# A change to a kernel

A Trainium2 kernel in raw Bass. Each change is traced through the code before it is run; then its result is given, and at the end why.

## The inputs

From the reference program:

~~~python
D_MODEL = 1024
BATCH = 1
SEQ = 1024
DEPTH = 1
DEC_BATCH = 8
DEC_SEQ = 8
PAST_LEN = 8192
PAGE_SIZE = 128
HEAD_DIM = 64
N_RET_HEADS = 8
N_ATT_HEADS = 8
RET_WIDTH = N_RET_HEADS * HEAD_DIM
ATT_WIDTH = N_ATT_HEADS * HEAD_DIM
MIX_WIDTH = RET_WIDTH + ATT_WIDTH
W_IN_COLS = 4 * RET_WIDTH + 3 * ATT_WIDTH
RET_CHUNK = 128
DIL_PATTERNS = ((128, 1), (512, 4), (2048, 16))
MAX_WINDOW = 2048
ATT_BLOCK = 128
N_BUCKETS = 32
MAX_DISTANCE = 2048
ROPE_BASE = 10000.0
D_FF = -(-8 * D_MODEL // (3 * 256)) * 256
NORM_EPS = 1e-6
GN_EPS = 1e-5
kernel_name = 'hymba_retention_dilated_swa_decoder_step'
_drawn_inputs = setup_inputs
def setup_inputs(seed: int = 0) -> dict:
    key = jax.random.key(seed)
    ks = jax.random.split(key, 20)
    f32 = jnp.float32
    L = min(MAX_WINDOW, PAST_LEN)
    nrm = lambda k, shape, s: jax.random.normal(k, shape, f32) * s
    gain = lambda k, shape: 1.0 + 0.05 * jax.random.normal(k, shape, f32)
    return {
        'x_prompt': nrm(ks[0], (BATCH, SEQ, D_MODEL), 1.0),
        'x_sample': nrm(ks[1], (DEC_BATCH, DEC_SEQ, D_MODEL), 1.0),
        'state_ret': nrm(ks[2], (DEPTH, DEC_BATCH, N_RET_HEADS, HEAD_DIM, HEAD_DIM), 1.0),
        'cache_k_win': nrm(ks[3], (DEPTH, DEC_BATCH, L, N_ATT_HEADS, HEAD_DIM), 1.0),
        'cache_v_win': nrm(ks[4], (DEPTH, DEC_BATCH, L, N_ATT_HEADS, HEAD_DIM), 1.0),
        'rel_bias': nrm(ks[5], (N_BUCKETS, N_ATT_HEADS), 0.5),
        'w_in': nrm(ks[6], (DEPTH, D_MODEL, W_IN_COLS), D_MODEL ** -0.5),
        'g_ret': gain(ks[7], (DEPTH, N_RET_HEADS, HEAD_DIM)),
        'w_out': nrm(ks[8], (DEPTH, MIX_WIDTH, D_MODEL), MIX_WIDTH ** -0.5),
        'g_pre_mix': gain(ks[9], (DEPTH, D_MODEL)),
        'g_post_mix': gain(ks[10], (DEPTH, D_MODEL)),
        'g_pre_ffn': gain(ks[11], (DEPTH, D_MODEL)),
        'g_post_ffn': gain(ks[12], (DEPTH, D_MODEL)),
        'w_gu': nrm(ks[13], (DEPTH, D_MODEL, 2 * D_FF), D_MODEL ** -0.5),
        'w_down': nrm(ks[14], (DEPTH, D_FF, D_MODEL), D_FF ** -0.5),
    }
def setup_inputs(seed=0):
    import zlib
    import numpy as np
    out = dict(_drawn_inputs(seed))
    spreads = {}
    factors = {}
    for name, (base, spread) in spreads.items():
        noise = np.random.default_rng([zlib.crc32(name.encode()), seed]).standard_normal(out[name].shape)
        drawn = base * np.exp(spread * noise) if base else spread * noise
        out[name] = __import__('jax').numpy.asarray(drawn.astype(out[name].dtype))
    for name, factor in factors.items():
        out[name] = (out[name] * factor).astype(out[name].dtype)
    return out
~~~

## The kernel

This version passes the check below. Parts that the changes do not touch are left out, as marked.

~~~python
import numpy as np
from contextlib import ExitStack
import concourse.bass as bass
from concourse import mybir
F32 = mybir.dt.float32
F32R = mybir.dt.float32r
ALU = mybir.AluOpType
ACT = mybir.ActivationFunctionType
AXX = mybir.AxisListType.X
D_MODEL, SEQ, DEC_B, DEC_T, PAST = 1024, 1024, 8, 8, 8192
HD, NH, NPAIR = 64, 8, 4
WID = NH * HD
# ... lines 13 to 15 left out
NS = DEC_B * DEC_T
NTOK = SEQ + NS
KT = D_MODEL // 128
PT = SEQ // 128
TT = PT + 1
# ... lines 21 to 23 left out
WIDE, REST, STILES = 8, 1536, 11
# ... lines 25 to 42 left out
def shape_constants():
# ... lines 44 to 54 left out
    lg = np.log1p(-np.exp2(-5.0 - np.arange(NH))).astype(f64)
# ... lines 56 to 69 left out
    c["c_bmask"] = (n[:, None] // DEC_T == np.arange(DEC_B)[None]).astype(np.float32)
# ... lines 71 to 81 left out
    c["c_whose"] = np.repeat(np.eye(3, dtype=np.float32), N_BUCKETS + 1, 0)
    return {k: np.ascontiguousarray(v) for k, v in c.items()}
def copy_windows(eng, A, kept, row, n):
    flat = lambda name: A[name][0].rearrange("b l h d -> b (l h d)")
    for new, old in (("ks_sample", "cache_k_win"), ("vs_sample", "cache_v_win")):
        eng.dma_start(flat(new)[:, bass.ds(row * WID, n * WID)],
# ... lines 88 to 93 stand in the diff
    return t + 2
def known(t, value):
    return isinstance(t, int) and t == value
TAB_ROWS = 128
ORDER = (2, 0, 1, 3, 4, 5, 6)
ROTATED, GATED, SCALED = (1, 2), 3, 4
RING_Z = 4
class RetentionInputs:
    NAMES = (("gain_q", "c_gain_q"), ("gain_k", "c_gain_k"), ("mask", "c_mask"), ("mask_s", "c_mask_s"),
             ("final", "c_final"), ("last_s", "c_last_s"), ("chunk_s", "c_chunk_s"), ("bmask", "c_bmask"))
    def __init__(self, nc, ctx, A):
        sb = lambda n, s: ctx.enter_context(nc.sbuf_tensor(n, s, F32))
        self.A, self.base = A, nc.sbuf_base
        self.zr = [sb(f"zr{t}", [128, 4, NH, HD]) for t in range(2)]
# ... lines 108 to 121 left out
def in_projection(nc, A, z, h_hi, h_lo, ident, kept, tab_row, tab, ret):
    GROUPS = ZC // WID
    HK = KT // 2
# ... lines 125 to 131 left out
    with ExitStack() as ctx:
        sb = lambda n, s, d=F32: ctx.enter_context(nc.sbuf_tensor(n, s, d))
        ps = lambda n, s: ctx.enter_context(nc.psum_tensor(n, s, F32))
        sem = lambda n: nc.alloc_semaphore("p1_" + n)
        w_raw = sb("w_raw", [128, 2, HK, WID])
        w_hi, w_lo = sb("w_hi", [128, 2, KT, WID], F32R), sb("w_lo", [128, 2, KT, WID], F32R)
# ... lines 138 to 140 left out
        rel, dist = sb("rel_row", [N_BUCKETS + 1, NH]), sb("dist_row", [N_BUCKETS + 1, TABW])
        row = sb("row", [NH, TABW])
        THIRD = TABW // 3
        g_rows, gT = sb("g_rows", [KT, 128]), sb("gT", [128, KT])
# ... lines 145 to 147 left out
        part, turned_part = sb("part", [128, 2, NH, HD]), sb("turned_part", [128, 2, NH, HD])
        t_ps = [ps(f"t_ps{i}", [128, HK, 128]) for i in range(2)]
# ... lines 150 to 169 left out
        with nc.Block() as block:
            @block.sync
            def _(sp):
# ... lines 173 to 187 left out
                sp.dma_start(ident[:, :], A["c_ident"]).then_inc(i_landed, 16)
# ... lines 189 to 225 left out
                sp.wait_ge(tab_stored, 16 * NH)
            @block.gpsimd
            def _(pool):
# ... lines 229 to 263 left out
            def _(act):
# ... lines 265 to 268 left out
                def split_weights(k, q):
# ... lines 270 to 272 left out
                    act.copy(w_hi[:, k % 2, HK * q:HK * q + HK, :], w_raw[:, q]).then_inc(w_hi_ready, 1)
# ... lines 274 to 301 left out
                for t in range(TT):
                    n = tile_rows(t)
                    for q in range(2):
                        act.wait_ge(hg_ready, 2 * t + q + 1)
                        act.copy(h_hi[:, HK * q:HK * q + HK, high_at(t)], hg[:, q, :, 0:n]).then_inc(hi_ready, 1)
# ... lines 307 to 324 left out
            def _(dve):
# ... lines 326 to 338 left out
                def rotate(k, t):
# ... lines 340 to 353 left out
                    for a, b in ((0, 32), (32, 0)):
                        mm = dve.scalar_tensor_tensor(turned_part[o, n % 2, :, a:a + 32], x[:, :, b:b + 32], rstd,
                                                      ret.rope[o, t, 1, a:a + 32].unsqueeze(1).broadcast_to([rows, NH, 32]),
# ... lines 357 to 360 left out
                dve.tensor_copy(gT[:, :], t_ps[1][:, 0, 0:KT]).then_inc(g_ready, 1)
                dve.wait_ge(g_ready, 1)
                for t in range(TT):
                    n = tile_rows(t)
                    for q in range(2):
# ... lines 366 to 368 left out
                        dve.tensor_tensor(hg[:, q, :, 0:n], t_ps[q][:, :, 0:n],
# ... lines 370 to 382 left out
                for n in range(3):
                    dve.wait_ge(row_done, n + 1)
                    dve.tensor_copy(row[:, n * THIRD:(n + 1) * THIRD], row_ps[0:NH, n, 0:THIRD]).then_inc(row_ready, 1)
# ... lines 386 to 395 left out
            def _(pe):
                def turn(t):
                    n = tile_rows(t)
                    pe.wait_ge(x_landed[t % 2], 16 * (t // 2 + 1))
                    for q in range(2):
                        if t >= 1:
                            pe.wait_ge(hg_ready, 2 * t + q - 1)
                        for k in range(HK):
                            col = (HK * q + k) * 128
                            mm = pe.transpose(t_ps[q][:, k, 0:n], xt[t % 2][own(t), col:col + 128], ident[own(t), own(t)])
                        mm.then_inc(turned, 1)
                def project(c, par, t):
                    if not isinstance(c, int) or c > 0 or t >= 3:
                        pe.wait_ge(z_evac, TT * c + t - 2)
                    terms = ((h_hi, w_hi), (h_hi, w_lo), (h_lo, w_hi))[:3 if t < PT else 2]
                    first, last = (0, 0), (KT - 1, len(terms) - 1)
                    for k in range(KT):
# ... lines 413 to 416 left out
                def first_pass(t, n):
                    x, w = ((h_hi, w_hi), (h_lo, w_hi), (h_hi, w_lo))[n]
                    for k in range(KT):
# ... lines 420 to 423 left out
                        mm = pe.matmul(z_ps[t][:, :], x[:, k, t * 128:t * 128 + 128], w[:, 0, k, :],
                                       start=(k, n) == (0, 0), stop=(k, n) == (KT - 1, 2))
# ... lines 426 to 429 left out
                pe.transpose(t_ps[1][:, 0, 0:KT], g_rows[:, :], ident[0:KT, 0:KT]).then_inc(g_turned, 1)
# ... lines 431 to 443 left out
                for n in range(3):
                    pe.matmul(row_ps[0:NH, n, 0:THIRD], rel[:, :], dist[:, n * THIRD:(n + 1) * THIRD],
                              start=True, stop=True).then_inc(row_done, 1)
                with pe.Fori(0, (GROUPS - 1) // 2) as i:
                    for par in (1, 0):
                        c = 2 * i + 2 - par
# ... lines 450 to 455 stand in the diff
    K, KEYS = N_BUCKETS + 1, STILES * 128
    rows = staticmethod(lambda g: 66 if g == 2 else 99)
    def __init__(self, nc, ctx, A, tab, bias_p, bias_s):
        sb = lambda n, s, d=F32: ctx.enter_context(nc.sbuf_tensor(n, s, d))
        sem = lambda n: nc.alloc_semaphore("p0_" + n)
        self.A, self.tab, self.bias_p, self.bias_s = A, tab, bias_p, bias_s
        self.rel = sb("rel", [3 * self.K, NH])
# ... lines 463 to 465 left out
        self.ps = ctx.enter_context(nc.psum_tensor("table_ps", [128, 512], F32))
# ... lines 467 to 475 left out
    def load_bias(self, eng):
        for h in range(NH):
            eng.dma_start(self.bias_p[:, h, :], bass.AP(tensor=self.tab.tensor, offset=h * TAB_ROWS * TABW + 127,
                                                        ap=[[TABW - 1, 128], [1, SEQ]])).then_inc(self.bias_landed, 16)
    def finish(self, sp):
        sp.wait_ge(self.bias_landed, 16 * NH)
# ... lines 482 to 494 left out
    def build_samples(self, eng, copy, n, bank):
        eng.wait_ge(self.bias_done, n + 1)
        w = min(512, self.KEYS - 512 * n)
        copy(self.bias_s[:, 512 * n:512 * n + w], bank[:, 0:w]).then_inc(self.bias_ready, 1)
    def sample_products(self, pe, n, bank):
# ... lines 500 to 503 left out
        for g in range(3):
            k = self.rows(g)
            mm = pe.matmul(bank[:, 0:w], self.rel_t[0:k, g].rearrange("n p c r t -> n (p c r t)"),
                           self.dist_s[0:k, g, 512 * n:512 * n + w], start=(g == 0), stop=(g == 2))
        mm.then_inc(self.bias_done, 1)
def retention(nc, A, z, mix, ident, ret, state_p, tab, bias_p, bias_s, kept_on, stored, sout_ready, ahead):
    with ExitStack() as ctx:
        sb = lambda n, s, d=F32: ctx.enter_context(nc.sbuf_tensor(n, s, d))
        ps = lambda n, s: ctx.enter_context(nc.psum_tensor(n, s, F32))
        sem = lambda n: nc.alloc_semaphore("p2_" + n)
        ret.zr += [sb(f"zr{t}", [128, 4, NH, HD]) for t in range(2, TT)]
# ... lines 515 to 520 left out
        kd = sb("kd", [NS, NH, HD])
        oc, sq = sb("oc", [128, 2, NH, HD]), sb("sq", [128, NH, HD])
        stat, mhalf = sb("stat2", [128, TT, 5, NH]), sb("mhalf2", [128, NH])
        mixr, S_out, S_last = kept_on
        S_in = sb("S_in", [128, DEC_B, NPAIR, 128])
        qdm = sb("qdm", [128, NPAIR, DEC_B * NS])
        vm = nc.alloc_sbuf_tensor_at("vm", [NS, DEC_B, WID], F32, offset=ret.base)
        qk_ps = [ps(f"qk_ps{i}", [128, NPAIR, 128]) for i in range(2)]
        in_ps = [ps(f"in_ps{i}", [128, NPAIR, 128]) for i in range(2)]
        o_ps = [ps(f"o_ps{i}", [128, NH, HD]) for i in range(2)]
        su_ps = ps("su_ps", [128, NPAIR, 128])
        (state_landed, qk_turned, qkT_ready, inner_done, inT_ready, update_done, S_ready, last_ready, o_done, sum_ready,
         mean_ready, oc_ready, sq_ready, square_sum_ready, var_ready, rstd_ready, on_ready, mix_ready, cleared, qd_ready,
         kd_ready, vm_ready) = map(
            sem, ("state_landed", "qk_turned", "qkT_ready", "inner_done", "inT_ready", "update_done", "S_ready", "last_ready",
                  "o_done", "sum_ready", "mean_ready", "oc_ready", "sq_ready", "square_sum_ready", "var_ready", "rstd_ready",
                  "on_ready", "mix_ready", "cleared", "qd_ready", "kd_ready", "vm_ready"))
        *mix_stored, state_stored = stored
        sample_ps = (su_ps, *in_ps, o_ps[1])
        SAMPLE = PT
        tables = DistanceTables(nc, ctx, A, tab, bias_p, bias_s)
        table_ps = (tables.ps, *(bank.rearrange("c p n -> c (p n)") for bank in qk_ps))
        def head(t, a, h, n=1):
            return zr[t][0:tile_rows(t), a, h:h + n, :].rearrange("t h d -> t (h d)")
# ... lines 545 to 551 left out
        with nc.Block() as block:
            @block.sync
            def _(sp):
# ... lines 555 to 578 left out
            def _(pool):
# ... lines 580 to 601 left out
            def _(act):
# ... lines 603 to 609 left out
                def square(t):
                    rows = tile_rows(t)
                    act.wait_ge(oc_ready, t + 1)
# ... lines 613 to 625 left out
            def _(dve):
# ... lines 627 to 636 left out
                def sample_queries():
# ... lines 638 to 641 left out
                    dve.tensor_copy(own, qT[:, SAMPLE % 2, :, 0:NS].rearrange("p a (b t) -> p a b t", b=DEC_B)).then_inc(qd_ready, 1)
# ... lines 643 to 658 left out
                def centre(t):
                    rows = tile_rows(t)
                    dve.wait_ge(o_done, t + 1)
                    dve.tensor_reduce(stat[0:rows, t, 0, :], o_ps[t % 2][0:rows], AXX, ALU.add).then_inc(sum_ready, 1)
# ... lines 663 to 667 left out
                    dve.tensor_tensor(oc[0:rows, t % 2], o_ps[t % 2][0:rows], spread(stat[0:rows, t, 1, :], [rows, NH, HD]),
                                      ALU.add).then_inc(oc_ready, 1)
# ... lines 670 to 702 left out
                one_sequence(dve, slice(0, DEC_B // 2 + 1))
# ... lines 704 to 720 left out
            def _(pe):
                def turn(t):
# ... lines 723 to 726 left out
                    for g in range(2):
                        for p in range(NPAIR):
                            mm = pe.transpose(qk_ps[g][:, p, 0:rows], head(t, g, 2 * p, 2), ident[0:rows, 0:rows])
# ... lines 730 to 741 left out
                def update(t):
                    if t:
                        pe.wait_ge(S_ready, t)
                    for p in range(NPAIR):
                        mm = pe.matmul(su_ps[:, p, :], head(t, 1, 2 * p, 2), head(t, 2, 2 * p, 2), start=True, stop=True)
                    mm.then_inc(update_done, 1)
                def output(t):
                    pe.wait_ge(inT_ready, t + 1)
                    if t >= 2:
                        pe.wait_ge(oc_ready, t - 1)
                    for p in range(NPAIR):
                        if t:
                            pe.matmul(o_ps[t % 2][:, 2 * p:2 * p + 2, :].rearrange("t h d -> t (h d)"), qT[:, t % 2, p, :], S[:, t % 2, p, :],
                                      start=True, stop=False)
                        for r in range(2):
                            mm = pe.matmul(o_ps[t % 2][:, 2 * p + r, :], inT[:, r, p, :], head(t, 2, 2 * p + r),
# ... lines 758 to 774 left out
                pe.wait_ge(oc_ready, SAMPLE - 1)
                for p in range(NPAIR):
                    for b in range(DEC_B):
                        pe.matmul(o_ps[0][0:NS, 2 * p:2 * p + 2, :].rearrange("t h d -> t (h d)"),
                                  qdm[:, p, b * NS:b * NS + NS], S_in[:, b, p, :], start=(b == 0), stop=False)
                    for r in range(2):
                        mm = pe.matmul(o_ps[0][0:NS, 2 * p + r, :], inT[0:NS, r, p, 0:NS], head(SAMPLE, 2, 2 * p + r),
# ... lines 782 to 785 left out
                pe.wait_ge(last_ready, 2)
                pe.wait_ge(oc_ready, PT)
                for p in range(NPAIR):
                    for r in range(2):
                        mm = pe.matmul(by_sequence(p, r), kd[:, 2 * p + r, :], vm[:, :, HD * (2 * p + r):HD * (2 * p + r + 1)],
                                       start=True, stop=True)
                    mm.then_inc(update_done, 1)
# ... lines 793 to 798 stand in the diff
        eng.dma_start(dst[:, :, :], rows[:, :, bass.ds((4 + n) * WID + p * 128, 128)]).then_inc(qk_landed, 16)
class Region:
    def __init__(self, nc, lo, hi):
        self.nc, self.next, self.hi = nc, lo, hi
    def __call__(self, name, shape, dtype=F32):
        here = self.next
        self.next += 4 * int(np.prod(shape[1:]))
        assert self.next <= self.hi, name
        return self.nc.alloc_sbuf_tensor_at(name, shape, dtype, offset=here)
def prompt_attention(nc, A, z, mix_t, bias, ident, q_n, k_n, qk_landed, clear, ahead, second_keys, spare, retained, state_s, S_out, sout_ready):
    UNITS, LAST = NPAIR * PT, NPAIR * PT - 1
    RING, PER_PAIR = 3, 28
# ... lines 811 to 818 left out
    on_act = lambda n: n % RING == RING - 1
    act_count = lambda n: (n + 1) // RING
    dve_count = lambda n: n + 1 - (n + 1) // RING
    with ExitStack() as ctx:
        sb = lambda n, s, d=F32: ctx.enter_context(nc.sbuf_tensor(n, s, d))
        ps = lambda n, s: ctx.enter_context(nc.psum_tensor(n, s, F32))
# ... lines 825 to 827 left out
        v_n = sb("v_n", [128, 2, PT, 128])
        qT, kT = sb("qT", [128, SEQ]), sb("kT", [128, SEQ])
        P_T = sb("P_T", [128, 2, 2, PT, 256])
        least, total, share = (sb(n, [128, UNITS, 2]) for n in ("least", "total", "share"))
        ones = spare("ones", [128, HD])
        S_ps = [ps(f"S_ps{r}", [128, SEQ]) for r in range(2)]
        T_ps = [ps(f"T_ps{i}", [128, 4, 128]) for i in range(RING)]
        O_ps = ps("O_ps", [128, 2, 256])
        v_landed = [sem(f"v_landed{i}") for i in range(2)]
        (act_evac, dve_evac, ones_set, S_done, E_ready, P_ready, T_done, share_ready, diag_ready, rep_ready,
         V_done, O_ready, O_stored) = map(
            sem, ("act_evac", "dve_evac", "ones_set", "S_done", "E_ready", "P_ready", "T_done", "share_ready",
                  "diag_ready", "rep_ready", "V_done", "O_ready", "O_stored"))
        with nc.Block() as block:
            @block.sync
            def _(sp):
                rows = z[0:SEQ, :].rearrange("(t p) c -> p t c", p=128)
                def load_values(p):
                    if p >= 2:
                        sp.wait_ge(V_done, 4 * (p - 1))
                    sp.dma_start(v_n[:, p % 2], rows[:, :, 6 * WID + p * 128:6 * WID + p * 128 + 128]).then_inc(v_landed[p % 2], 16)
# ... lines 849 to 869 left out
            def _(pool):
                pool.memset(ones[:, :], 1.0).then_inc(ones_set, 1)
                clear(pool)
                for g in range(UNITS):
# ... lines 874 to 876 left out
                    for r in range(2):
                        pool.tensor_scalar(diag[:, g % 2, r], ident[:, :], share[:, g, r:r + 1], None,
                                           ALU.mult).then_inc(diag_ready, 1)
            @block.scalar
            def _(act):
                def exp(g, r):
                    n = (tile(g) + 1) * 128
                    act.wait_ge(E_ready, 2 * g + r + 1)
                    act.activation(S[:, g % 2, r, 0:n], S[:, g % 2, r, 0:n], ACT.Exp, bias=least[:, g, r:r + 1], scale=-1.0,
                                   accum_out=total[:, g, r:r + 1]).then_inc(P_ready, 1)
                def evacuate(g):
                    for r in range(2):
                        for i in range(parts(g)):
                            if on_act(turn_at(g, r, i)):
# ... lines 891 to 894 left out
                                act.copy(P_T[:, g // 2 % 2, r, 4 * i:4 * i + top, 128 * (g % 2):128 * (g % 2) + 128],
                                         T_ps[n % RING][:, 0:top, :]).then_inc(act_evac, 1)
# ... lines 897 to 925 left out
            def _(dve):
                def scores(g, r):
# ... lines 928 to 931 left out
                    dve.tensor_tensor_reduce(S[:, g % 2, r, 0:n], S_ps[r][:, 0:n], bias[:, h, SEQ - n:SEQ], -1.0, 3e38,
                                             ALU.add, ALU.min, accum_out=least[:, g, r:r + 1]).then_inc(E_ready, 1)
                def evacuate(g):
                    for r in range(2):
                        for i in range(parts(g)):
                            if not on_act(turn_at(g, r, i)):
# ... lines 938 to 941 left out
                                dve.tensor_copy(P_T[:, g // 2 % 2, r, 4 * i:4 * i + top, 128 * (g % 2):128 * (g % 2) + 128],
                                                T_ps[n % RING][:, 0:top, :]).then_inc(dve_evac, 1)
                def prepare(p):
                    for i in range(4):
                        if not on_act(prep_at(p, i)):
# ... lines 947 to 950 left out
                            src = T_ps[n % RING][:].rearrange("c t n -> c (t n)")
# ... lines 952 to 977 left out
            def _(pe):
                def free(n):
                    if n >= RING and on_act(n - RING):
                        pe.wait_ge(act_evac, act_count(n - RING))
                    elif n >= RING:
                        pe.wait_ge(dve_evac, dve_count(n - RING))
                def prepare(p):
                    pe.wait_ge(qk_landed, 32 * p + 32)
                    for i in range(4):
                        n = prep_at(p, i)
                        free(n)
                        for t in range(4):
                            mm = pe.transpose(T_ps[n % RING][:, t, :], (q_n, k_n)[i // 2][:, 4 * (i % 2) + t, :], ident[:, :])
                        mm.then_inc(T_done, 1)
                def scores(g):
# ... lines 993 to 996 left out
                    if g:
                        pe.wait_ge(E_ready, 2 * g)
                    for k in range(0, n, 512):
                        m = min(n, k + 512)
                        for r in range(2):
                            d = slice(HD * r, HD * r + HD)
                            mm = pe.matmul(S_ps[r][:, k:m], qT[d, q0:q0 + 128], kT[d, k:m], start=True, stop=True)
                    mm.then_inc(S_done, 1)
                def turn(g):
                    for r in range(2):
                        pe.wait_ge(P_ready, 2 * g + r + 1)
                        for i in range(parts(g)):
                            n = turn_at(g, r, i)
                            free(n)
                            for k in range(4 * i, min(tile(g) + 1, 4 * i + 4)):
                                mm = pe.transpose(T_ps[n % RING][:, k % 4, :], S[:, g % 2, r, k * 128:k * 128 + 128], ident[:, :])
                            mm.then_inc(T_done, 1)
                def values(b):
# ... lines 1015 to 1026 left out
                    for k in range(last + 1):
                        c = 128 if k == last else 0
                        for r in range(2):
                            mm = pe.matmul(O_ps[HD * r:HD * r + HD, 0, c:256], v_n[:, p % 2, k, HD * r:HD * r + HD],
# ... lines 1031 to 1034 left out
                scores(0)
                for g in range(UNITS):
                    if g < LAST:
                        scores(g + 1)
                    if g >= 2 and g % 2 == 0:
                        values(g // 2 - 1)
                    turn(g)
# ... lines 1042 to 1047 stand in the diff
    eng.dma_start(K[:, par, WIDE:WIDE + 2, :].rearrange("p j c -> p (j c)"), rest(rows)).then_inc(landed[par], 16)
    eng.dma_start(K[0:DEC_T, par, STILES - 1, :], z[SEQ + b * DEC_T:SEQ + b * DEC_T + DEC_T, 5 * WID:6 * WID]).then_inc(landed[par], 16)
def load_values(eng, A, z, V, landed, b):
    rows, dst = window(A["cache_v_win"], b), V[b % 2]
    eng.dma_start(dst[:, 0:WIDE, :].rearrange("p j c -> p (j c)"), wide(rows, 0, WIDE)).then_inc(landed[b % 2], 16)
    eng.dma_start(dst[:, WIDE:WIDE + 2, :].rearrange("p j c -> p (j c)"), rest(rows)).then_inc(landed[b % 2], 16)
    eng.dma_start(dst[0:DEC_T, STILES - 1, :], z[SEQ + b * DEC_T:SEQ + b * DEC_T + DEC_T, 6 * WID:7 * WID]).then_inc(landed[b % 2], 16)
# ... lines 1055 to 1060 left out
def sample_attention(nc, A, z, mix_t, bias_s, ident, K, V_first, q_n, K_landed, V_landed, q_landed, out, w_b):
    RING, GROUPS, EARLY_KEYS = 4, 3, 7
    KEYS = STILES * 128
# ... lines 1064 to 1070 left out
    def prob_at(b, g):
        return PER * (b + 1) - GROUPS + (EARLY_KEYS if b + 1 < DEC_B else 0) + g
# ... lines 1073 to 1075 left out
    with ExitStack() as ctx:
        sb = lambda n, s, d=F32: ctx.enter_context(nc.sbuf_tensor(n, s, d))
        ps = lambda n, s: ctx.enter_context(nc.psum_tensor(n, s, F32))
        sem = lambda n: nc.alloc_semaphore("p4_" + n)
        V = (V_first, sb("V_second", [128, STILES, WID]))
        KT = sb("KT", [128, 2, NPAIR, KEYS])
        Q = sb("Q", [128, NPAIR, DEC_B, 32])
        E, P_T = sb("E4", [128, KEYS]), sb("P_T4", [128, STILES, 128])
        least, total, share = (sb(n, [128, DEC_B]) for n in ("least4", "total4", "share4"))
        O, O_T = sb("O4", [128, 128]), sb("O_T4", [128, NPAIR, NS])
        T_ps = [ps(f"T4_ps{i}", [128, 4, 128]) for i in range(RING)]
        S_ps = ps("S4_ps", [128, GROUPS * 512])
        O_ps = ps("O_ps4", [128, 4, 128])
        (set_up, q_turned, Q_ready, T_done, act_evac, dve_evac, S_done, E_ready, P_ready, share_ready, V_done, O_ready,
         out_turned, out_ready, stored) = map(
            sem, ("set_up", "q_turned", "Q_ready", "T_done", "act_evac", "dve_evac", "S_done", "E_ready", "P_ready",
                  "share_ready", "V_done", "O_ready", "out_turned", "out_ready", "stored"))
        with nc.Block() as block:
            @block.sync
            def _(sp):
# ... lines 1096 to 1098 left out
                for b in range(2, DEC_B):
# ... lines 1100 to 1104 left out
                sp.wait_ge(T_done, key_at(DEC_B - 2, STILES - 1) + 1)
# ... lines 1106 to 1108 left out
                sp.wait_ge(out_ready, DEC_B)
# ... lines 1110 to 1112 left out
            def _(pool):
# ... lines 1114 to 1116 left out
            def evacuate(eng, copy, evac, b, n, dst):
                eng.wait_ge(T_done, n + 1)
                copy(dst, T_ps[n % RING][:, 0:dst.shape[1], :]).then_inc(evac, 1)
            def keys_out(eng, copy, evac, b, j):
                evacuate(eng, copy, evac, b, key_at(b, j), KT[:, b % 2, :, 128 * j:128 * j + 128])
            def probs_out(eng, copy, evac, b, g):
                eng.wait_ge(V_done, b) if b else None
                evacuate(eng, copy, evac, b, prob_at(b, g), P_T[:, 4 * g:4 * g + len(tiles(g)), :])
            @block.scalar
            def _(act):
                def exp(b):
                    act.wait_ge(E_ready, b + 1)
                    act.activation(E[:, :], E[:, :], ACT.Exp, bias=least[:, b:b + 1], scale=-1.0,
# ... lines 1130 to 1143 left out
                def queries():
                    act.wait_ge(q_turned, 1)
                    act.wait_ge(set_up, 2)
                    for r in range(2):
                        d = slice(HD * r, HD * r + HD)
                        x = act.copy(Q[d, :, :, DEC_T * r:DEC_T * r + DEC_T],
                                     O_ps[d, 2:4, :].rearrange("d x (q b t) -> d (x q) b t", q=2, b=DEC_B))
                    x.then_inc(Q_ready, 1)
                for b in range(DEC_B + 1):
                    for j in range(EARLY_KEYS):
                        if b < DEC_B and on_act(key_at(b, j)):
# ... lines 1155 to 1157 left out
                    for g in range(GROUPS):
                        if b and on_act(prob_at(b - 1, g)):
                            probs_out(act, act.copy, act_evac, b - 1, g)
                    for j in range(EARLY_KEYS, STILES):
                        if b < DEC_B and on_act(key_at(b, j)):
# ... lines 1163 to 1165 left out
                    else:
                        scale(b - 1)
                        if b + 1 < DEC_B:
# ... lines 1169 to 1171 left out
            def _(dve):
                def add_bias(b):
                    dve.wait_ge(S_done, b + 1)
                    if b:
                        dve.wait_ge(T_done, prob_at(b - 1, GROUPS - 1) + 1)
                    dve.tensor_tensor_reduce(E[:, :], S_ps[:, 0:KEYS], bias_s[:, :], -1.0, 3e38, ALU.add, ALU.min,
                                             accum_out=least[:, b:b + 1]).then_inc(E_ready, 1)
# ... lines 1179 to 1181 left out
                for b in range(DEC_B + 1):
                    for j in range(EARLY_KEYS):
                        if b < DEC_B and not on_act(key_at(b, j)):
# ... lines 1185 to 1187 left out
                    for g in range(GROUPS):
                        if b and not on_act(prob_at(b - 1, g)):
                            probs_out(dve, dve.tensor_copy, dve_evac, b - 1, g)
                    for j in range(EARLY_KEYS, STILES):
                        if b < DEC_B and not on_act(key_at(b, j)):
                            keys_out(dve, dve.tensor_copy, dve_evac, b, j)
                    if b < DEC_B:
                        add_bias(b)
            @block.tensor
            def _(pe):
# ... lines 1198 to 1201 left out
                def free(n):
                    if n >= RING and on_act(n - RING):
                        pe.wait_ge(act_evac, act_count(n - RING))
                    elif n >= RING:
                        pe.wait_ge(dve_evac, dve_count(n - RING))
                def turn_keys(b, js):
                    pe.wait_ge(K_landed[b % 2], 48 * (b // 2) + 48)
                    for j in js:
                        n = key_at(b, j)
                        free(n)
                        for p in range(NPAIR):
                            mm = pe.transpose(T_ps[n % RING][:, p, :], K[:, b % 2, j, 128 * p:128 * p + 128], ident[:, :])
                        mm.then_inc(T_done, 1)
                def turn_probs(b):
                    pe.wait_ge(P_ready, b + 1)
                    for g in range(GROUPS):
                        n = prob_at(b, g)
                        free(n)
                        for m, j in enumerate(tiles(g)):
                            mm = pe.transpose(T_ps[n % RING][:, m, :], E[:, 128 * j:128 * j + 128], ident[:, :])
                        mm.then_inc(T_done, 1)
                def turn_queries():
                    pe.wait_ge(q_landed, 16)
                    for p in range(NPAIR):
                        mm = pe.transpose(O_ps[:, 2 + p // 2, NS * (p % 2):NS * (p % 2) + NS], q_n[:, 128 * p:128 * p + 128],
                                          ident[0:NS, 0:NS])
                    mm.then_inc(q_turned, 1)
                def scores(b):
# ... lines 1230 to 1232 left out
                    else:
                        pe.wait_ge(E_ready, b)
                    for g in range(GROUPS):
                        w = keys(g)
                        for p in range(NPAIR):
                            mm = pe.matmul(S_ps[32 * p:32 * p + 32, w], Q[:, p, b, :], KT[:, b % 2, p, w], start=True, stop=True)
                    mm.then_inc(S_done, 1)
                def values(b):
                    copied(prob_at(b, GROUPS - 1))
# ... lines 1242 to 1251 left out
                def turn_out(b):
                    pe.wait_ge(O_ready, b + 1)
                    pe.transpose(O_ps[:, 1, :], O[:, :], ident[:, :]).then_inc(out_turned, 1)
                for b in range(DEC_B + 1):
                    if b < DEC_B:
# ... lines 1257 to 1259 left out
                    if b < DEC_B:
                        turn_keys(b, range(EARLY_KEYS, STILES))
                    if b:
                        values(b - 1)
                    else:
                        turn_queries()
                    if b < DEC_B:
# ... lines 1267 to 1272 stand in the diff
class Layout:
    W_A = BASE
    M_IN = W_A + 2 * HELD * PIECE
    W_B = M_IN + 4 * PIECE
    M_SPLIT = W_B + 2 * HELD * PIECE
    LATE = M_SPLIT + 4 * PIECE
# ... lines 1279 to 1286 left out
    H = GU_FIRST + 4 * PIECE
class OutInputs:
    def __init__(self, nc, A, mix, mix_t):
        at = lambda n, s, o, d=F32: nc.alloc_sbuf_tensor_at(n, s, d, offset=o)
        self.A, self.mix, self.mix_t = A, mix, mix_t
        self.w_hi = (at("wo_hi_a", [128, HELD, D_MODEL], Layout.W_A, F32R), at("wo_hi_b", [128, HELD, D_MODEL], Layout.W_B, F32R))
# ... lines 1293 to 1295 left out
        self.m_n, self.x_n = at("m_n", [128, 2, D_MODEL], Layout.M_IN), at("x_n", [128, 2, D_MODEL], Layout.M_IN + 2 * PIECE)
        self.m_T = self.m_n[:, :, WID:].rearrange("c s (p n) -> c s p n", p=NPAIR)
# ... lines 1298 to 1306 left out
    def load_rows(self, eng, t):
        n = tile_rows(t)
        eng.dma_start(self.m_n[0:n, t % 2, 0:WID], self.mix[t * 128:t * 128 + n, :]).then_inc(self.m_landed[t % 2], 16)
# ... lines 1310 to 1315 left out
    def split(self, pool):
        for k in range(HELD):
            pool.wait_ge(self.w_landed[k], 16)
            pool.tensor_copy(self.w_hi[0][:, k, :], self.w_a[:, k, :]).then_inc(self.split_hi, 1)
            pool.wait_ge(self.split_hi, k + 1)
            pool.tensor_tensor(self.w_lo[0][:, k, :], self.w_a[:, k, :], self.w_hi[0][:, k, :].bitcast(F32),
                               ALU.subtract).then_inc(self.split_lo, 1)
class OutProjection:
    def __init__(self, nc, ctx, A, x_mid, h_hi, h_lo, ident, inputs, w_b):
        at = lambda n, s, o, d=F32: nc.alloc_sbuf_tensor_at(n, s, d, offset=o)
        ps = lambda n, s: ctx.enter_context(nc.psum_tensor(n, s, F32))
        sem = lambda n: nc.alloc_semaphore("p5_" + n)
        self.A, self.x_mid, self.h_hi, self.h_lo, self.ident, self.inputs, self.w_b = A, x_mid, h_hi, h_lo, ident, inputs, w_b
        self.m_hi = at("m_hi", [128, 2, KT, 128], Layout.M_SPLIT, F32R)
        self.m_lo = at("m_lo", [128, 2, KT, 128], Layout.M_SPLIT + 2 * PIECE, F32R)
        late = lambda n, s, i: at(n, s, Layout.LATE + i * PIECE)
        self.y, self.xm, self.xn = late("y5", [128, D_MODEL], 0), late("xm", [128, 2, D_MODEL], 1), late("xn5", [128, D_MODEL], 3)
        self.hg, self.g_post = late("hg5", [128, 2, KT // 2, 128], 4), late("g_post", [128, D_MODEL], 5)
        self.g_rows, self.gT = at("g_rows5", [KT, 128], Layout.SMALL), at("gT5", [128, KT], Layout.SMALL + 512)
# ... lines 1335 to 1337 left out
        self.m_ps, self.x_ps = ps("m5_ps", [128, KT // 2, 128]), [ps(f"x5_ps{i}", [128, KT // 2, 128]) for i in range(2)]
# ... lines 1339 to 1347 left out
    HK = KT // 2
# ... lines 1349 to 1351 left out
    def sync(self, sp, load_gate_up):
# ... lines 1353 to 1359 left out
        for t in range(2, TT):
            sp.wait_ge(self.m_turned, t - 1)
            self.inputs.load_rows(sp, t)
            sp.wait_ge(self.m_lo_ready, t - 1)
            self.inputs.load_turned(sp, t)
# ... lines 1365 to 1375 left out
    def gpsimd(self, pool):
        pool.memset(self.mhalf[:, :], -0.5).then_inc(self.set_up, 1)
        pool.wait_ge(self.set_up, 1)
        for t in range(TT):
# ... lines 1380 to 1382 left out
            pool.wait_ge(self.inputs.x_landed[t % 2], 16 * (t // 2) + 16)
# ... lines 1384 to 1387 left out
            pool.tensor_tensor(self.xm[:, t % 2, :], self.y[:, :], self.inputs.x_n[:, t % 2, :], ALU.add).then_inc(self.xm_ready, 1)
# ... lines 1389 to 1392 left out
    def low(self, pool, t):
        for q in range(2):
# ... lines 1395 to 1397 left out
            pool.tensor_tensor(self.h_lo[cut], self.hg[:, q, :, 0:n], self.h_hi[cut].bitcast(F32), ALU.subtract).then_inc(self.lo_ready, 1)
    def scalar(self, act, split_gate_up):
# ... lines 1400 to 1408 left out
        for k in range(HELD):
            if k == 1:
                mix_high(0)
            act.wait_ge(self.inputs.w_landed[k], 32)
            act.copy(self.inputs.w_hi[1][:, k, :], self.w_b[:, k, :]).then_inc(self.w_hi_ready, 1)
# ... lines 1414 to 1433 left out
    def high(self, act, t):
        for q in range(2):
            act.wait_ge(self.hg_ready, self.half(t, q))
            n = tile_rows(t)
            act.copy(self.h_hi[:, self.HK * q:self.HK * q + self.HK, t * 128:t * 128 + n],
                     self.hg[:, q, :, 0:n]).then_inc(self.hi_ready, 1)
    def vector(self, dve, split_gate_up):
        def mix_low(t):
            dve.wait_ge(self.m_hi_ready, t + 1)
            for q in range(2):
# ... lines 1444 to 1446 left out
                src = self.inputs.m_T[:, t % 2] if q else self.m_ps[:, :, :]
                x = dve.tensor_tensor(dst, src[:, :, 0:n], self.m_hi[cut][:, :, 0:n].bitcast(F32), ALU.subtract)
            x.then_inc(self.m_lo_ready, 1)
        for k in range(HELD):
# ... lines 1451 to 1453 left out
            dve.tensor_tensor(self.inputs.w_lo[1][:, k, :], self.w_b[:, k, :], self.inputs.w_hi[1][:, k, :].bitcast(F32),
                              ALU.subtract).then_inc(self.w_lo_ready, 1)
        dve.wait_ge(self.g_post_landed, 16)
        for t in range(TT):
            if t < PT:
                mix_low(t + 1)
            if t == 0:
                dve.wait_ge(self.g_turned, 1)
                dve.tensor_copy(self.gT[:, :], self.x_ps[0][:, 0, 0:KT]).then_inc(self.g_ready, 1)
# ... lines 1463 to 1482 left out
    def gain(self, dve, t):
        for q in range(2):
# ... lines 1485 to 1487 left out
            dve.tensor_tensor(self.hg[:, q], self.x_ps[q][:, :, :],
                              spread(self.gT[:, self.HK * q:self.HK * q + self.HK], [128, self.HK, 128]),
                              ALU.mult).then_inc(self.hg_ready, 1)
    def tensor(self, pe):
        def turn_mix(t):
            pe.wait_ge(self.inputs.m_landed[t % 2], 32 * (t // 2) + 32)
            if t >= 1:
                pe.wait_ge(self.m_lo_ready, t)
            for k in range(self.HK):
                mm = pe.transpose(self.m_ps[:, k, :], self.inputs.m_n[:, t % 2, 128 * k:128 * k + 128], self.ident[:, :])
            mm.then_inc(self.m_turned, 1)
        def products(t, c, k):
            w_hi, w_lo = (w[k // HELD][:, k % HELD, c:c + 512] for w in (self.inputs.w_hi, self.inputs.w_lo))
            terms = ((self.m_hi, w_hi), (self.m_hi, w_lo), (self.m_lo, w_hi))[:3 if t < PT else 2]
            for n, (x, w) in enumerate(terms):
                mm = pe.matmul(self.y_ps[t % 2][:, c:c + 512], x[:, t % 2, k, :], w, start=(k, n) == (0, 0),
                               stop=(k, n) == (KT - 1, len(terms) - 1))
            return mm
        def project(t):
# ... lines 1507 to 1509 left out
            for c in range(0, D_MODEL, 512):
                for k in range(KT):
                    mm = products(t, c, k)
            mm.then_inc(self.y_done, 1)
        def project_first():
# ... lines 1515 to 1517 left out
                    products(0, c, k)
            for k in range(HELD, KT):
                pe.wait_ge(self.w_lo_ready, k - HELD + 1)
                for c in range(0, D_MODEL, 512):
                    mm = products(0, c, k)
            mm.then_inc(self.y_done, 1)
# ... lines 1524 to 1529 stand in the diff
                pe.transpose(self.x_ps[0][:, 0, 0:KT], self.g_rows[:, :], self.ident[0:KT, 0:KT]).then_inc(self.g_turned, 1)
                continue
            if t < PT:
                turn_mix(t + 1)
            project(t)
            self.turn(pe, t - 1)
    def turn(self, pe, t):
# ... lines 1537 to 1539 left out
        for q in range(2):
            if t >= 1:
                pe.wait_ge(self.hg_ready, self.half(t - 1, q))
            for k in range(self.HK):
                c = (self.HK * q + k) * 128
                mm = pe.transpose(self.x_ps[q][:, k, :], self.xn[:, c:c + 128], self.ident[:, :])
            mm.then_inc(self.x_turned, 1)
def out_and_ffn(nc, A, z, x_mid, h_hi, h_lo, ident, kept, inputs, w_b):
    HK, SUB, GROUP_D = KT // 2, 2, 2 * TT
    GROUPS = D_FF // (128 * SUB)
# ... lines 1550 to 1560 left out
    with ExitStack() as ctx:
        at = lambda n, s, o, d=F32: nc.alloc_sbuf_tensor_at(n, s, d, offset=o)
        ps = lambda n, s: ctx.enter_context(nc.psum_tensor(n, s, F32))
        out = OutProjection(nc, ctx, A, x_mid, h_hi, h_lo, ident, inputs, w_b)
        sem = lambda n: nc.alloc_semaphore("p6_" + n)
        raw, raw_first = at("raw6", [128, 2, D_MODEL], Layout.RAW), at("raw_first", [128, 2, D_MODEL], Layout.GU_FIRST + 2 * PIECE)
        sub = [KT, 2, 128]
# ... lines 1568 to 1579 left out
        d_ps = [t.rearrange("p k n -> p (k n)") for t in (out.m_ps, *out.x_ps, ps("d_ps", [128, 4, 128]))]
# ... lines 1581 to 1598 left out
        with nc.Block() as block:
            @block.sync
            def _(sp):
# ... lines 1602 to 1644 left out
            def _(pool):
# ... lines 1646 to 1672 left out
                for n, (p_out, s_out) in enumerate((("k_prompt", "ks_sample"), ("v_prompt", "vs_sample"))):
                    cols = slice((5 + n) * WID, (6 + n) * WID)
                    pool.dma_start(A[p_out][0, 0].rearrange("s h d -> s (h d)"), z[0:SEQ, cols]).then_inc(kept, 16)
                    pool.dma_start(A[s_out][0, :, L - DEC_T:L].rearrange("b t h d -> b t (h d)"),
                                   z[SEQ:NTOK, cols].rearrange("(b t) c -> b t c", b=DEC_B)).then_inc(kept, 16)
# ... lines 1678 to 1690 left out
            def _(act):
# ... lines 1692 to 1756 left out
            def _(dve):
# ... lines 1758 to 1813 left out
                for u in range(UNITS):
# ... lines 1815 to 1821 left out
                    if u >= 3:
                        t = 3 * u - 9
                        if u == UNITS - 1:
                            dve.wait_ge(f_ready, UNITS * GROUPS)
                            dve.tensor_tensor(fold[:, :], ident[:, 0:NS], ident[:, NS:128], ALU.add).then_inc(fold_ready, 1)
# ... lines 1827 to 1835 left out
            def _(pe):
# ... lines 1837 to 1911 left out
def hymba_layer(nc, A):
# ... lines 1913 to 1918 left out
    with nc.sbuf_tensor("ident", [128, 128], F32) as ident, ExitStack() as for_retention:
# ... lines 1920 to 1922 left out
        with nc.cleanup_on_exit():
            with nc.sbuf_tensor("h_hi", [128, KT, SEQ + 2 * NS], F32R) as h_hi, \
                 nc.sbuf_tensor("h_lo", [128, KT, SEQ], F32R) as h_lo:
# ... lines 1926 to 1959 left out
        with nc.sbuf_tensor("out_inputs", [128, (Layout.W_B - Layout.W_A) // 4], F32):
# ... lines 1961 to 1963 left out
        h_hi, h_lo = (nc.alloc_sbuf_tensor_at(f"h2_{n}", [128, KT, NTOK], F32R, offset=Layout.H + i * KT * 4 * NTOK)
# ... lines 1965 to 1978 left out
~~~

## The check

Each version is built for the chip and then run in the instruction-level simulator with its race detector on. The run must end, and the outputs must be finite and agree with the reference within bounds. A version can fail by a data race, a semaphore race, a deadlock, NaN or inf, wrong values, a read of memory that it has not written, or a refusal by the build. The simulator fills memory that was never written with NaN and refuses most reads of bytes that still belong to an earlier tile.

## Change 1, to the kernel above

~~~diff
--- before.py
+++ after.py
@@ -88,6 +88,9 @@
                       flat(old)[:, bass.ds(row * WID + DEC_T * WID, n * WID)]).then_inc(kept, 16)
 def tile_rows(t):
     return 128 if t < PT else NS
+def keep_awake(pe, bank, x, w, n):
+    for _ in range(n):
+        pe.matmul(bank, x, w, start=True, stop=True)
 def spread(ap, shape):
     return ap.unsqueeze(2).broadcast_to(shape)
 def by(t):
@@ -450,6 +453,7 @@
                         pe.wait_ge(w_lo_ready, 2 * c + 2)
                         for t in range(TT):
                             project(c, par, t)
+                keep_awake(pe, t_ps[0][:, :, :], h_hi[:, 0, 0:128], w_hi[:, 0, 0, :], 16)
 def diagonal(t4, par):
     return t4[HD * par:HD * par + HD, :, HD * par:HD * par + HD]
 class DistanceTables:
@@ -793,6 +797,8 @@
                 pe.wait_ge(qkT_ready, TT)
                 for n in (1, 2):
                     tables.sample_products(pe, n, table_ps[n])
+                pe.wait_ge(oc_ready, TT)
+                keep_awake(pe, o_ps[0][:, :, :], ident[:, :], head(0, 0, 0, NH), 4)
 def load_pair(eng, z, q_n, k_n, qk_landed, p):
     rows = z[0:SEQ, :].rearrange("(t p) c -> p t c", p=128)
     for n, dst in enumerate((q_n, k_n)):
@@ -1042,6 +1048,7 @@
                     if tile(g) == PT - 2 and pair(g) < NPAIR - 1:
                         prepare(pair(g) + 1)
                 values(UNITS // 2 - 1)
+                keep_awake(pe, T_ps[0][:, :, :], ident[:, :], v_n[:, 0, 0:4, :], 4)
 def load_keys(eng, A, z, K, landed, b):
     rows, par = window(A["cache_k_win"], b), b % 2
     eng.dma_start(K[:, par, 0:WIDE, :].rearrange("p j c -> p (j c)"), wide(rows, 0, WIDE)).then_inc(landed[par], 16)
@@ -1267,6 +1274,8 @@
                         scores(b)
                     if b:
                         turn_out(b - 1)
+                pe.wait_ge(E_ready, DEC_B)
+                keep_awake(pe, S_ps[:, 0:512], ident[:, :], E[:, 0:512], 4)
 BASE = 17024
 PIECE = 4 * D_MODEL
 HELD = KT // 2
@@ -1524,6 +1533,7 @@
         turn_mix(0)
         for t in range(TT):
             if t == 0:
+                keep_awake(pe, self.x_ps[0][:, :, :], self.ident[:, :], self.inputs.m_n[:, 0, 0:512], 2)
                 project_first()
                 turn_mix(1)
                 pe.wait_ge(self.g_landed, 16)
~~~

### Trace

1. Hunks in order.
   - `keep_awake` is a helper: n matmuls with `start=True, stop=True`, no wait and no increment.
   - Phase 1, after the group loop: 16 matmuls into `t_ps[0]` from `h_hi[:, 0, 0:128]` and `w_hi[:, 0, 0, :]`.
   - Retention: wait `oc_ready` >= TT, then 4 matmuls into `o_ps[0]` from `ident` and `head(0, 0, 0, NH)`.
   - Prompt attention: 4 into `T_ps[0]` from `ident` and `v_n[:, 0, 0:4, :]`.
   - Sample attention: wait `E_ready` >= 8, then 4 into `S_ps[:, 0:512]` from `ident` and `E[:, 0:512]`.
   - Output projection, t == 0: 2 into `x_ps[0]` from `ident` and `m_n[:, 0, 0:512]`, between `turn_mix(0)` and `project_first()`.

2. Shapes. `t_ps[0]`, `T_ps[0]` and `x_ps[0]` are 4*128 = 512 fp32; `o_ps[0]` is 8*64 = 512; `S_ps[:, 0:512]` is 512. Each is 2 KiB, one bank. Every moving operand has 512 columns and every stationary 128, and both sides share a dtype (F32R with F32R, F32 with F32). The build has no visible ground for refusal.

3. Phase 1. Is slot 0 of `w_hi` stable? `c = 2 * i + 2 - par` runs 1, 2, 3, 4, 5, 6; the last group, 6, sits in slot 0, and with seven groups no later split follows. `t_ps[0]` was last read by VectorE making `hg` for tile 8, and ScalarE's `h_hi` copy waits for that. The wait ahead of `project` that covers `h_hi` is left out, though using tile 8's `h_hi` needs one. Nothing printed reads `t_ps[0]` afterwards.

4. Retention. `centre(t)` gives one `oc_ready` per tile, so the ninth (t = 8) follows the last read of `o_ps[0]`; `wait_ge(oc_ready, TT)` with TT = 9 covers it. Tile 8's output was issued earlier on this queue, so the wait can be met. `vm` is placed at `ret.base`, which was taken before `zr0` was allocated: 8*512*4 = 16384 bytes over the two 8192-byte tensors `zr0` and `zr1`, partitions 0 to 63. `head(0, 0, 0, NH)` thus reads `vm` bytes under the old name. The earlier `by_sequence` matmul reads `vm` on the same queue, so its writer must already be finished; the wait is in a left-out line. The product is discarded. Whether the simulator objects to the old name remains a small doubt.

5. Prompt attention. `v_n` slot 0 holds pair 2; pair 3 uses slot 1 and there is no pair 4. `T_ps[0]` must be evacuated before `values(15)` can read `P_T`; the waits are in left-out lines. A load placed over `v_n` by `ahead` or `second_keys` cannot be judged from the printed lines.

6. Sample attention. `add_bias(7)` is the last read of `S_ps`, and `E_ready` reaches 8 at its end. ScalarE then rewrites `E` in place. Could the new read meet that write? `turn_probs(7)` waits `P_ready` >= 8 earlier on the PE queue, so the exponential has finished. `add_bias` stops at b = 7. Closed.

7. Output projection. Landed data: `turn_mix(0)` waits `m_landed[0]` >= 32, both loads of slot 0, so the 512 columns are written. `x_ps[0]` is afterwards overwritten by the PE's own gain transpose, in order. The question left is who writes `m_n` slot 0 next.

8. In `sync`, the loop starts at t = 2: `sp.wait_ge(self.m_turned, t - 1)` is a wait for 1, then `self.inputs.load_rows(sp, t)` writes `self.m_n[0:n, t % 2, 0:WID]`: slot 0, columns 0 to 511, all 128 partitions. `m_turned` becomes 1 at the last transpose of `turn_mix(0)`, through `mm.then_inc(self.m_turned, 1)`. The two added matmuls come after that increment and read exactly those bytes. They signal nothing before the load. Before the change the last PE read of these columns was the transpose carrying the increment; now the release is early. The wait on `m_lo_ready` in that loop comes after `load_rows`, so it does not help.

9. Does PE order rescue it? The Trainium skill's TensorE page says matmuls complete in program order, but that places the new ones after the increment, not before the DMA. The architecture page says engines synchronise only through semaphores. For t = 3 the load goes to slot 1, which the new read does not touch. Lines 1353 to 1359 precede the loop and are left out; no printed line shows a wait there for later PE work.

10. Weighing. The PSUM banks close, and the alias in retention is a minor doubt. The `m_n` read against the tile-2 row load is unordered on the printed semaphores. The garbage product is overwritten, so values would stay right; the forecast is a reported data race between the SP load and the PE read.

Verdict before the run: it fails with a data race (chance of passing: 7 in 100).

### Result

The version read memory that it had not written, or went out of bounds.

~~~text
RuntimeError: Attempt to read data for sbuf tensor zr0 (id: 7) accessed memory that's potentially conflicting with
  - vm_1829 (line 531, 
~~~

## Trying a fix

Step 4 found it as a doubt: the added `head(0, 0, 0, NH)` is the refused `zr0` read, over `vm`; the message is cut. The operand must stay live, and `ident` does. `ident` also replaces the `m_n` read of step 8, released too early by `m_turned`.

~~~diff
--- before.py
+++ after.py
@@ -799,5 +799,5 @@
                     tables.sample_products(pe, n, table_ps[n])
                 pe.wait_ge(oc_ready, TT)
-                keep_awake(pe, o_ps[0][:, :, :], ident[:, :], head(0, 0, 0, NH), 4)
+                keep_awake(pe, o_ps[0][:, 0:2, :].rearrange("t h d -> t (h d)"), ident[:, :], ident[:, :], 16)
 def load_pair(eng, z, q_n, k_n, qk_landed, p):
     rows = z[0:SEQ, :].rearrange("(t p) c -> p t c", p=128)
@@ -1534,5 +1534,5 @@
         for t in range(TT):
             if t == 0:
-                keep_awake(pe, self.x_ps[0][:, :, :], self.ident[:, :], self.inputs.m_n[:, 0, 0:512], 2)
+                keep_awake(pe, self.x_ps[0][:, 0, :], self.ident[:, :], self.ident[:, :], 8)
                 project_first()
                 turn_mix(1)
~~~

Both patched calls read only `ident`, which earlier PE transposes already use, so neither the `vm` overlay nor the tile-2 row load can meet them. Each output is 128 fp32 columns of an idle bank, and the counts 16 and 8 keep the streamed columns at 2048 and 1024. The refusal may have hidden a fault at `v_n` or `E`, whose surroundings are partly left out; that is the main risk, though their printed waits look sufficient. Chance of passing: 77 in 100.

The patched version passed the check.

The run confirms that with both operands changed to `ident` the version passes; it was not run on a chip. The `zr0` read is gone, which cures the fault without added order. The two hunks were tested only together, so that the `m_n` hunk was needed is not proven. Given up are the 512-column operands: 16 and 8 matmuls of 128 columns replace 4 and 2, for the same 2048 and 1024 columns.

## Why change 1 failed

The rule that decides the case is the checker's ownership rule: a read is made under one tensor's name, and most such reads, this matmul's among them, are refused when another tensor has taken the bytes. The overlap comes from `ret.base`, which is `nc.sbuf_base` taken before `zr0` is allocated and then used as the `offset` of `vm`. Before the change, the printed reads of tile 0 belong to its own turn, update and output; the wait guarding the handover to `vm` is left out.

By the code a chip would likely take no harm. The `vm` writes must be finished for the preceding matmuls, `wait_ge(oc_ready, TT)` frees `o_ps[0]`, and no printed line reads the product. On a chip: not run.

The trace in hindsight. Step 4 had the alias and the right byte counts, then went wrong in "Whether the simulator objects to the old name remains a small doubt." The stated check tracks which tile owns bytes. Program order and a discarded product answer a race or a wrong value, not ownership, so the printed `offset=ret.base` and `head(0, 0, 0, NH)` settled the outcome. Step 10 repeated the error by ranking this refusal below the later `m_n` read.

Steps 7 and 8 remain a plausible second fault: `m_turned` is raised before the two added matmuls, and `load_rows(sp, 2)` then overwrites slot 0. Lines 1353 to 1359 and 1507 to 1517 are left out in part, so the printed code does not settle it, and the simulator stopped earlier, so this race was never tested. The patched version does not have it, because its added matmuls there read `ident` instead of `m_n`.

To carry over. When an added read uses an old tensor late in a phase, compare its byte range with every tensor that has since taken those bytes, such as one placed at a fixed offset over it. If a newer tensor owns those bytes, this checker refuses most reads of them, a matmul's as here included, even when the read is ordered and its result is discarded.
